# A change to a kernel

A Trainium2 kernel in raw Bass. Each change is traced through the code before it is run; then its result is given, and at the end why.

## The inputs

From the reference program:

~~~python
D_MODEL = 1024
BATCH = 1
SEQ = 512
DEPTH = 2
CTX_LEN = 256
GRID_W = 64
HEAD_DIM = 64
N_GROUPS = 4
GROUP_HEADS = D_MODEL // (N_GROUPS * HEAD_DIM)
GW = GROUP_HEADS * HEAD_DIM
D_MIX = N_GROUPS * GW
DIFF_HALF = HEAD_DIM // 2
Q_BLOCK = 128
ROPE_BASE = 10000.0
DECAY_LORA = 64
ICLR_LORA = 64
GATE_LORA = 128
RWKV_GN_EPS = 64e-5
RWKV_COLS = 3 * GW + 2 * DECAY_LORA + 2 * ICLR_LORA + GATE_LORA
GDN_CONV = 3
GDN_CHUNK = 64
GDN_COLS = 4 * GW + 4 * GROUP_HEADS
WIN_H = 8
WIN_W = 16
ATTN_COLS = 3 * GW
IN_COLS = ATTN_COLS + RWKV_COLS + GDN_COLS + ATTN_COLS
PEER_HEADS = 8
PEER_KEYS = 128
PEER_EXPERTS = PEER_KEYS * PEER_KEYS
PEER_QDIM = 256
PEER_HALF = PEER_QDIM // 2
PEER_TOPK = 16
PEER_BLOCK = 128
DN_ALPHA = (2 * DEPTH) ** 0.25
DN_BETA = (8 * DEPTH) ** -0.25
LN_EPS = 1e-5
kernel_name = 'hybrid_diffusion_parallel_groups_peer'
F32 = jnp.float32
~~~

The reference program's inputs, by name, type and shape:

~~~text
x: float32 [1, 512, 1024]
c: float32 [1, 1024]
ctx: float32 [1, 256, 1024]
c_ctx: float32 [1024]
w_ada: float32 [2, 1024, 6144]
b_ada: float32 [2, 6144]
w_in: float32 [2, 1024, 3728]
w_out: float32 [2, 1024, 1024]
ln_mix_g: float32 [2, 1024]
ln_mix_b: float32 [2, 1024]
ln_ffn_g: float32 [2, 1024]
ln_ffn_b: float32 [2, 1024]
diff_lam: float32 [2, 4, 32]
diff_norm_g: float32 [2, 64]
rwkv_mu: float32 [2, 2, 1152]
rwkv_w0: float32 [2, 2, 256]
rwkv_w2: float32 [2, 2, 64, 256]
rwkv_a0: float32 [2, 2, 256]
rwkv_a2: float32 [2, 2, 64, 256]
rwkv_g2: float32 [2, 128, 256]
rwkv_kk: float32 [2, 256]
rwkv_ka: float32 [2, 256]
rwkv_rk: float32 [2, 4, 64]
rwkv_ln_g: float32 [2, 256]
rwkv_ln_b: float32 [2, 256]
gdn_conv: float32 [2, 3, 768]
gdn_a_log: float32 [2, 2, 4]
gdn_dt_bias: float32 [2, 2, 4]
gdn_norm_g: float32 [2, 64]
nat_rpb: float32 [2, 4, 15, 31]
peer_wq: float32 [2, 1024, 2048]
peer_keys: float32 [2, 8, 2, 128, 128]
peer_u: float32 [2, 16384, 1024]
peer_v: float32 [2, 16384, 1024]
~~~

## The kernel

This version passes the check below. Parts that the changes do not touch are left out, as marked.

~~~python
from contextlib import ExitStack, contextmanager
import numpy as np
import concourse.bass as bass
import concourse.mybir as mybir
F32 = mybir.dt.float32
U32 = mybir.dt.uint32
ALU = mybir.AluOpType
ACT = mybir.ActivationFunctionType
X = mybir.AxisListType.X
P = 128
D = 1024
SEQ = 512
CTX = 256
TOK = CTX + SEQ
TILES = TOK // P
CTX_TILES = CTX // P
DEPTH = 2
GRID_W = 64
HD = 64
HEADS = 4
GW = HEADS * HD
# ... lines 22 to 31 left out
KT = D // P
# ... lines 33 to 36 left out
C = 64
CHUNKS = TOK // C
CTX_CHUNKS = CTX // C
LEVELS = (1, 2, 4, 8, 16, 32)
PH, PK, TOPK = 8, 128, 16
# ... lines 42 to 49 left out
def constants():
    c = {}
    i = np.arange(P)
    same = (i[:, None] // C) == (i[None, :] // C)
# ... lines 54 to 57 left out
    both = lambda m: np.stack([m.T, m])
# ... lines 59 to 65 left out
    rope = np.zeros((2, TOK, HD), np.float32)
    rope[0] = 1
    for part, pos in ((0, t // GRID_W), (1, t % GRID_W)):
        ang = pos.astype(np.float32)[:, None] * inv
        for half in (0, 1):
            o = 32 * half + 16 * part
            rope[0, CTX:, o:o + 8] = rope[0, CTX:, o + 8:o + 16] = np.cos(ang)
            rope[1, CTX:, o:o + 8] = -np.sin(ang)
            rope[1, CTX:, o + 8:o + 16] = np.sin(ang)
# ... lines 75 to 112 left out
def sbuf(nc, l, name, shape, dt=F32):
    return nc.sbuf_tensor(f"{name}{l}", shape, dt)
# ... lines 115 to 148 left out
def ada_stage(nc, t, s, consts, once):
    rounds = 2
    with ExitStack() as es:
# ... lines 152 to 155 left out
        row = es.enter_context(sbuf(nc, 0, "ada_rows", [P, rounds, 256]))
        ps = es.enter_context(psum(nc, 0, "ada_ps", [P, rounds, 512]))
        with stage(nc, "cond_in", "once_in", "zeroed", "bias_in", "silu_done", "round_done", "row_done", "rows_out", "w0_in", "w1_in") as \
# ... lines 159 to 189 left out
            def _(pe):
                pe.wait_ge(silu_done, 1)
                for a in range(rounds):
                    pe.wait_ge(w_in[a], 16)
                    for k in range(KT):
                        for g in range(4):
                            mm = pe.matmul(ps[32 * g:32 * g + 32, a, 0:256], cond[:, k, :], w[:, a, k, g * 256:(g + 1) * 256], start=(k == 0), stop=(k == KT - 1))
                            if k == KT - 1:
                                mm.then_inc(round_done, 1)
# ... lines 199 to 204 left out
def attention_stages(nc, l, t, s, consts):
    with ExitStack() as es:
        sb = lambda n, sh: es.enter_context(sbuf(nc, l, n, sh))
        b = {"qA": sb("at_qA", [P, 2, TOK]), "kA": sb("at_kA", [P, 2, TOK]), "qD": sb("at_qD", [P, 2, TOK]),
             "kD": sb("at_kD", [P, 2, TOK]), "vA": sb("at_vA", [P, TILES, GW]), "vD": sb("at_vD", [P, TILES, GW]),
             "lam": sb("at_lam", [P, 8]), "g": sb("at_g", [P, HD])}
        qk_stage(nc, l, t, s, b, consts)
        attend_stage(nc, l, t, s, b, consts)
def qk_stage(nc, l, t, s, b, consts):
    with ExitStack() as es:
# ... lines 215 to 218 left out
        ps = es.enter_context(psum(nc, l, "qk_ps", [P, 2, 2, 4, P]))
# ... lines 220 to 222 left out
        with stage(nc, "in0", "in1", "v_in", "lv_in", "rot_ready", "tr_done", "copied", "dots_ready", "exps_ready", "dve_step") as \
# ... lines 224 to 226 left out
            def _(sp):
                for i in range(TILES):
                    if i >= 2:
                        sp.wait_ge(tr_done, 2 * (i - 1))
                    rows = slice(p_row(i), p_row(i) + P)
                    sp.dma_start(a[i % 2][:], s["p"][rows, COL_A:COL_A + 512]).then_inc(tile_in[i % 2], 16)
                    sp.dma_start(tab[i % 2][:], t["k_rope"][i]).then_inc(tile_in[i % 2], 16)
                    sp.dma_start(d[i % 2][:], s["p"][rows, COL_D:COL_D + 512]).then_inc(tile_in[i % 2], 16)
                    if i == 1:
                        sp.dma_start(lv[:].rearrange("p a b -> p (a b)"), over_rows(t["diff_lam"][l])).then_inc(lv_in, 16)
                        sp.dma_start(b["g"][:], over_rows(t["diff_norm_g"][l])).then_inc(lv_in, 16)
                for v, col in (("vA", COL_A), ("vD", COL_D)):
                    for first, last in ((0, CTX_TILES), (CTX_TILES, TILES)):
                        sp.dma_start(b[v][:, first:last], s["p"][p_row(first):p_row(first) + (last - first) * P, col + 2 * GW:col + 3 * GW]
                                     .rearrange("(i p) n -> p i n", p=P)).then_inc(v_in, 16)
                sp.wait_ge(v_in, 64)
            @block.vector
            def _(v):
                link = chained(v, dve_step)
                for i in range(TILES):
                    u = i % 2
                    v.wait_ge(tile_in[u], 48 * (i // 2 + 1))
                    if i >= 2:
                        v.wait_ge(tr_done, 2 * (i - 1))
                    v.tensor_tensor(rot[u][:].rearrange("p (h e) -> p h e", h=8), a[u][:].rearrange("p (h e) -> p h e", h=8), over_heads(tab[u][:, 0]), ALU.mult)
                    for x in range(2):
                        mul = v.tensor_tensor(pairs(t2[u][:])[:, :, :, x], pairs(a[u][:])[:, :, :, 1 - x], over_heads(table(tab[u][:, 1])[:, :, x]), ALU.mult)
                    link(mul)
                    v.tensor_tensor(rot[u][:], rot[u][:], t2[u][:], ALU.add).then_inc(rot_ready, 1)
                v.wait_ge(lv_in, 32)
                for k in range(2):
                    link(v.tensor_tensor(pr[:, k, :], lv[:, 2 * k, :], lv[:, 2 * k + 1, :], ALU.mult))
                v.tensor_reduce(lam[:, 2:4], pr[:], X, ALU.add).then_inc(dots_ready, 1)
                v.wait_ge(exps_ready, 1)
                link(v.tensor_tensor(lam[:, 6:7], lam[:, 4:5], lam[:, 5:6], ALU.subtract))
                link(v.tensor_tensor(lam[:, 0:1], lam[:, 6:7], consts["layer"][:, 0:1], ALU.add))
                link(v.tensor_scalar(b["g"][:], b["g"][:], consts["layer"][:, 1:2], None, ALU.mult))
            @block.tensor
            def _(pe):
                for i in range(TILES):
                    u = i % 2
                    pe.wait_ge(tile_in[u], 48 * (i // 2 + 1))
                    if i >= 2:
                        pe.wait_ge(copied, 4 * (i - 1))
                    for k in range(4):
                        tr = pe.transpose(ps[:, u, 1, k, :], d[u][:, k * P:(k + 1) * P], consts["ident"][:])
                    tr.then_inc(tr_done, 1)
                    pe.wait_ge(rot_ready, i + 1)
                    for k in range(4):
                        tr = pe.transpose(ps[:, u, 0, k, :], rot[u][:, k * P:(k + 1) * P], consts["ident"][:])
                    tr.then_inc(tr_done, 1)
            @block.scalar
            def _(act):
                for i in range(TILES):
                    cols = slice(i * P, (i + 1) * P)
                    for n, (bank, q, k) in enumerate(((1, "qD", "kD"), (0, "qA", "kA"))):
                        act.wait_ge(tr_done, 2 * i + n + 1)
                        act.activation(b[q][:, :, cols], ps[:, i % 2, bank, 0:2], ACT.Copy, scale=HD ** -0.5 if q == "qD" else 1.0).then_inc(copied, 1)
                        act.activation(b[k][:, :, cols], ps[:, i % 2, bank, 2:4], ACT.Copy).then_inc(copied, 1)
                act.wait_ge(dots_ready, 1)
                act.activation(lam[:, 4:6], lam[:, 2:4], ACT.Exp).then_inc(exps_ready, 1)
def attend_stage(nc, l, t, s, b, consts):
    tiles = list(range(CTX_TILES, TILES)) + (list(range(CTX_TILES)) if l + 1 < DEPTH else [])
    pairs = [(i, h) for i in tiles for h in range(HEADS)]
    NX, NT = len(pairs), len(tiles)
    keys_of = lambda x: TOK if pairs[x][0] >= CTX_TILES else CTX
    groups_of = lambda x: ((0, 3), (3, 6)) if keys_of(x) == TOK else ((0, 2),)
    turns = [(x, g, k) for x in range(NX) for g in range(2) for k in range(len(groups_of(x)))]
    turn_at = {job: n for n, job in enumerate(turns)}
    BATCHES = ((0, NT - 2), (NT - 2, NT)) if NT > 4 else ((0, NT - 1), (NT - 1, NT))
    SCALE_A = 32 ** -0.5
    with ExitStack() as es:
        sb = lambda n, sh: es.enter_context(sbuf(nc, l, "at_" + n, sh))
        eA, eD = [[sb(f"{n}{u}", sh) for u in range(2)] for n, sh in (("eA", [P, 2, TOK]), ("eD", [P, TOK]))]
        pA, pD = [[sb(f"{n}{u}", [P, TOK]) for u in range(2)] for n in ("pA", "pD")]
        ptA, ptD = [[sb(f"{n}{u}", [P, TILES, P]) for u in range(2)] for n in ("ptA", "ptD")]
        sA, sD = [[sb(f"{n}{u}", [P, 4, 2]) for u in range(2)] for n in ("sA", "sD")]
        bias = [sb(f"bias{u}", [P, HEADS, SEQ]) for u in range(2)]
        o, sq, r = sb("o", [P, TILES, 2, GW]), sb("sq", [P, TILES, GW]), sb("r", [P, 3, TILES * HEADS])
        later = LATER if l == 0 else []
# ... lines 307 to 316 stand in the diff
                (block, scoreA_done, scoreD_done, expA_done, expD_done, maxA_ready, maxD_ready, probsA_ready, probsD_ready, bias0_in, bias1_in,
                 bias_used, turned, pt_ready, av_done, o_kept, sq_ready, root_done, o_ready, o_gone, dve_step,
                 zeroed, ab_in, aw0_in, aw1_in, ada_done, ada_kept, ada_gone):
            bias_in = (bias0_in, bias1_in)
            rounds_of = lambda ll: len([m for m in later if m[0] == ll])
            def store_rows(eng, ll, g):
                first, a0 = len([m for m in later if m[0] < ll]), [a for n, a in later if n == ll][0]
                for k in range(2):
                    eng.dma_start(ada_columns(s["mods"][ll][k:k + 1, :])[:, g, a0:], arow[32 * g + k:32 * g + k + 1, first:first + rounds_of(ll)]).then_inc(ada_gone, 16)
            @block.sync
            def _(sp):
                def load_bias(n):
                    if tiles[n] >= CTX_TILES:
                        if n >= 2:
                            sp.wait_ge(bias_used, HEADS * (n - 1))
                        sp.dma_start(bias[n % 2][:], t["bias"][l, tiles[n] - CTX_TILES]).then_inc(bias_in[n % 2], 16)
                def store(n, col, g):
                    sp.dma_start(s["y"][tiles[n] * P:(tiles[n] + 1) * P, col:col + GW], o[:, n, g]).then_inc(o_gone, 16)
                def load_ada(m):
                    if m >= 2:
                        sp.wait_ge(ada_done, 4 * (m - 1))
                    ll, a = later[m]
                    sp.dma_start(aw[:, m % 2], t["w_ada"][ll].rearrange("(k p) n -> p k n", p=P)[:, :, a * 1024:(a + 1) * 1024]).then_inc((aw0_in, aw1_in)[m % 2], 16)
                load_bias(0)
                if later:
                    sp.dma_start(cond[:], s["cond"]).then_inc(ab_in, 16)
                    sp.wait_ge(zeroed, 1)
                    for ll in range(DEPTH):
                        mine = [m for m in range(len(later)) if later[m][0] == ll]
                        a0 = later[mine[0]][1]
                        for g in range(4):
                            sp.dma_start(arow[ada_rows(g), mine[0]:mine[-1] + 1],
                                         ada_columns(t["b_ada"][ll].unsqueeze(0))[:, g, a0:].to_broadcast([2, len(mine), 256])).then_inc(ab_in, 16)
                for m in range(min(2, len(later))):
                    load_ada(m)
                load_bias(1)
                loaded = 2
                for n in range(NT):
                    while loaded < len(later) and ADA_AT[loaded - 2] < HEADS * (n + 1):
                        load_ada(loaded)
                        loaded += 1
                    if n + 2 < NT:
                        load_bias(n + 2)
                    sp.wait_ge(o_kept, n + 1)
                    store(n, 3 * GW, 1)
                    if later and n == ROWS_AT:
                        sp.wait_ge(ada_kept, rounds_of(0))
                        for g in range(4):
                            store_rows(sp, 0, g)
                for m, (first, end) in enumerate(BATCHES):
                    sp.wait_ge(o_ready, m + 1)
                    for n in range(first, end):
                        store(n, 0, 0)
                if later:
                    assert loaded == len(later)
                    sp.wait_ge(ada_kept, len(later))
                    for g in range(2):
                        store_rows(sp, 1, g)
                    sp.wait_ge(ada_gone, 16 * 8 * DEPTH)
                sp.wait_ge(o_gone, 32 * NT)
            @block.gpsimd
            def _(pool):
                if later:
                    pool.memset(arow[:], 0.0).then_inc(zeroed, 1)
            @block.tensor
            def _(pe):
                def score_A(x):
# ... lines 384 to 396 stand in the diff
                    if x:
                        pe.wait_ge(expD_done, x)
                    for c0 in range(0, keys_of(x), 512):
                        c1 = min(keys_of(x), c0 + 512)
                        mm = pe.matmul(slotD[:, c0:c1], b["qD"][at:at + 64, h // 2, i * P:(i + 1) * P], b["kD"][at:at + 64, h // 2, c0:c1], start=True, stop=True)
                    mm.then_inc(scoreD_done, 1)
# ... lines 403 to 413 stand in the diff
                    pe.wait_ge(pt_ready, turn_at[(x, g, len(groups_of(x)) - 1)] + 1)
                    if h == 0 and g == 0 and x:
                        pe.wait_ge(o_kept, x // HEADS)
                    pt, v = (ptA, ptD)[g][x % 2], b[("vA", "vD")[g]]
                    nk = keys_of(x) // P
                    for kt in range(nk):
                        mm = pe.matmul(ps[:, OUT, g * GW + h * HD:g * GW + (h + 1) * HD], pt[:, kt, :], v[:, kt, h * HD:(h + 1) * HD], start=(kt == 0), stop=(kt == nk - 1))
                    mm.then_inc(av_done, 1)
                def ada_round(m):
                    if m == 0:
                        pe.wait_ge(ab_in, 16 * (1 + 4 * DEPTH))
                    pe.wait_ge((aw0_in, aw1_in)[m % 2], 16 * (m // 2 + 1))
                    for k in range(KT):
                        for g in range(4):
                            mm = pe.matmul(ada_out[32 * g:32 * g + 32], cond[:, k, :], aw[:, m % 2, k, g * 256:(g + 1) * 256], start=(k == 0), stop=(k == KT - 1))
                            if k == KT - 1:
                                mm.then_inc(ada_done, 1)
                def warm_up():
                    for n in range(WARM):
                        pe.matmul(ps[:, OUT, :], consts["ident"][:], b["kA"][:, 0, 0:512], start=True, stop=True)
                score_A(0)
                score_D(0)
                if not later:
                    warm_up()
                for x in range(NX + 1):
                    if x:
                        turn(x - 1, 1, 0)
                        weigh(x - 1, 0)
                        if len(groups_of(x - 1)) == 2:
                            turn(x - 1, 1, 1)
                    if x + 1 < NX:
                        score_A(x + 1)
                    if x:
                        weigh(x - 1, 1)
                    if x < NX:
                        turn(x, 0, 0)
                        if later and x in ADA_AT:
                            pe.wait_ge(expD_done, x + 1)
                            ada_round(ADA_AT.index(x))
                        if x + 1 < NX:
                            score_D(x + 1)
                        if len(groups_of(x)) == 2:
                            turn(x, 0, 1)
            @block.scalar
            def _(act):
                def exp_A(x):
                    act.wait_ge(maxA_ready, x + 1)
                    if x >= 2:
                        act.wait_ge(probsA_ready, x - 1)
                    for u in range(2):
                        act.activation(eA[x % 2][:, u, 0:keys_of(x)], slotsA[:, u, 0:keys_of(x)], ACT.Exp, bias=sA[x % 2][:, 1, u:u + 1], scale=SCALE_A,
                                       accum_out=sA[x % 2][:, 2, u:u + 1]).then_inc(expA_done, 1)
                def exp_D(x):
                    act.wait_ge(maxD_ready, x + 1)
                    if x >= 2:
                        act.wait_ge(probsD_ready, x - 1)
                    act.activation(eD[x % 2][:, 0:keys_of(x)], slotD[:, 0:keys_of(x)], ACT.Exp, bias=sD[x % 2][:, 1, 0:1], scale=1.0,
                                   accum_out=sD[x % 2][:, 2, 0:1]).then_inc(expD_done, 1)
                def keep_turned(x, g):
                    if x >= 2:
# ... lines 474 to 480 stand in the diff
                    act.activation(r[:, 1, first * HEADS:end * HEADS], r[:, 0, first * HEADS:end * HEADS], ACT.Sqrt).then_inc(root_done, 1)
                for x in range(NX + 1):
                    if x < NX:
                        exp_A(x)
                    if x:
                        keep_turned(x - 1, 1)
                    if x < NX:
                        exp_D(x)
                        keep_turned(x, 0)
                    if x == HEADS * BATCHES[0][1] + 1:
                        root(0)
                root(1)
                if later:
                    act.wait_ge(ada_kept, len(later))
                    for g in range(2, 4):
                        store_rows(act, 1, g)
            @block.vector
            def _(v):
                link = chained(v, dve_step)
                def max_A(x):
                    st, nk = sA[x % 2], keys_of(x)
                    v.wait_ge(scoreA_done, 2 * x + 2)
                    if x >= 2:
                        v.wait_ge(expA_done, 2 * (x - 1))
                    link(v.tensor_reduce(st[:, 0, :], slotsA[:, :, 0:nk], X, ALU.max))
                    v.tensor_scalar(st[:, 1, :], st[:, 0, :], -SCALE_A, None, ALU.mult).then_inc(maxA_ready, 1)
                def max_D(x):
                    i, h = pairs[x]
                    st, nk, n = sD[x % 2], keys_of(x), x // HEADS
                    v.wait_ge(scoreD_done, x + 1)
                    if x >= 2:
                        v.wait_ge(expD_done, x - 1)
                    if i >= CTX_TILES:
                        v.wait_ge(bias_in[n % 2], 16 * (n // 2 + 1))
                        v.tensor_tensor(slotD[:, CTX:nk], slotD[:, CTX:nk], bias[n % 2][:, h, :], ALU.add).then_inc(bias_used, 1)
                        v.wait_ge(bias_used, x + 1)
                    if later and x - 1 in ADA_AT:
                        m = ADA_AT.index(x - 1)
                        v.wait_ge(ada_done, 4 * (m + 1))
                        v.tensor_tensor(arow[:, m], ada_out, arow[:, m], ALU.add).then_inc(ada_kept, 1)
                    link(v.tensor_reduce(st[:, 0, 0:1], slotD[:, 0:nk], X, ALU.max))
                    v.tensor_scalar(st[:, 1, 0:1], st[:, 0, 0:1], -1.0, None, ALU.mult).then_inc(maxD_ready, 1)
                def probs_A(x):
                    st, nk, e = sA[x % 2], keys_of(x), eA[x % 2]
                    v.wait_ge(expA_done, 2 * x + 2)
                    if x >= 2:
                        v.wait_ge(turned, turn_at[(x - 2, 0, len(groups_of(x - 2)) - 1)] + 1)
                    link(v.reciprocal(st[:, 3, :], st[:, 2, :]))
                    link(v.tensor_scalar(e[:, 1, 0:nk], e[:, 1, 0:nk], st[:, 3, 1:2], b["lam"][:, 0:1], ALU.mult, ALU.mult))
                    v.scalar_tensor_tensor(pA[x % 2][:, 0:nk], e[:, 0, 0:nk], st[:, 3, 0:1], e[:, 1, 0:nk], ALU.mult, ALU.subtract).then_inc(probsA_ready, 1)
                def probs_D(x):
                    st, nk = sD[x % 2], keys_of(x)
                    v.wait_ge(expD_done, x + 1)
                    if x >= 2:
                        v.wait_ge(turned, turn_at[(x - 2, 1, len(groups_of(x - 2)) - 1)] + 1)
                    link(v.reciprocal(st[:, 3, 0:1], st[:, 2, 0:1]))
                    v.tensor_scalar(pD[x % 2][:, 0:nk], eD[x % 2][:, 0:nk], st[:, 3, 0:1], None, ALU.mult).then_inc(probsD_ready, 1)
                def keep_out(n):
                    v.wait_ge(av_done, 2 * HEADS * (n + 1))
                    v.tensor_copy(o[:, n].rearrange("p g e -> p (g e)"), ps[:, OUT, :]).then_inc(o_kept, 1)
                def squares(m):
                    first, end = BATCHES[m]
                    cols = slice(first * HEADS, end * HEADS)
                    v.wait_ge(o_kept, end)
                    link(v.tensor_tensor(sq[:, first:end], o[:, first:end, 0], o[:, first:end, 0], ALU.mult))
                    link(v.tensor_reduce(r[:, 2, cols], sq[:, first:end].rearrange("p n (h e) -> p (n h) e", e=HD), X, ALU.add))
                    v.tensor_scalar(r[:, 0, cols], r[:, 2, cols], 1.0 / HD, NORM_EPS, ALU.mult, ALU.add).then_inc(sq_ready, 1)
                def normed(m):
                    first, end = BATCHES[m]
                    cols = slice(first * HEADS, end * HEADS)
                    heads = lambda x: x.rearrange("p n (h e) -> p n h e", e=HD)
                    v.wait_ge(root_done, m + 1)
                    link(v.reciprocal(r[:, 2, cols], r[:, 1, cols]))
                    link(v.tensor_tensor(heads(sq[:, first:end]), heads(o[:, first:end, 0]),
                                         r[:, 2, cols].rearrange("p (n h) -> p n h", h=HEADS).unsqueeze(3).to_broadcast([P, end - first, HEADS, HD]), ALU.mult))
                    v.tensor_tensor(o[:, first:end, 0].rearrange("p n (h e) -> p n h e", e=HD), heads(sq[:, first:end]),
                                    b["g"][:].unsqueeze(1).unsqueeze(1).to_broadcast([P, end - first, HEADS, HD]), ALU.mult).then_inc(o_ready, 1)
                for x in range(NX + 2):
                    if x >= 2 and x % HEADS == 1:
                        keep_out((x - 2) // HEADS)
# ... lines 561 to 589 left out
def read_columns(l, i, col, wide):
    first, end = col, col + wide
    if l + 1 == DEPTH and i < CTX_TILES:
        for a, b in UNREAD:
            if a <= first < b:
                first = min(b, end)
            if a < end <= b:
                end = max(a, first)
    return first - col, end - col
# ... lines 599 to 601 left out
    for tiles in ((0, 1), (2, 3), (4, 5)):
# ... lines 603 to 611 left out
def inflow_stage(nc, l, t, s, consts):
# ... lines 613 to 616 left out
    chunk_of = lambda job: (SCAN_CHUNKS if job[0] == "scan" else ATTN_CHUNKS)[job[2]]
    products = [r for r, job in enumerate(jobs) if job[0] != "norm"]
# ... lines 619 to 621 left out
    norm_job = {job[1:]: r for r, job in enumerate(jobs) if job[0] == "norm"}
# ... lines 623 to 625 left out
    with ExitStack() as es:
        sb = lambda n, sh: es.enter_context(sbuf(nc, l, "pp_" + n, sh))
        uT, w = sb("uT", [P, KT, TOK]), [sb(f"win{u}", [P, KT, WCHUNK]) for u in range(2)]
# ... lines 629 to 645 left out
        ps = es.enter_context(psum(nc, l, "pp_ps", [P, 8, 512]))
        RING_AT, TURN, RAW_W, RAW_A, GSUMS = 4, 0, 1, 2, 3
# ... lines 648 to 656 left out
        with stage(nc, *names, pool_dmas=True) as (block, *sems):
# ... lines 658 to 737 left out
            def _(pe):
                def turn(r):
                    i, half = jobs[r][1:]
                    pe.wait_ge(u_ready, i + 1)
                    for k in range(4):
                        kk_ = 4 * half + k
                        tr = pe.transpose(ps[:, RING_AT + r % 4, k * P:(k + 1) * P], h[i % 2][:, kk_ * P:(kk_ + 1) * P], consts["ident"][:])
                    tr.then_inc(ring_done, 1)
                def product(r):
# ... lines 747 to 750 left out
                    for k in range(KT):
                        mm = pe.matmul(ps[:, RING_AT + r % 4, lo:hi], uT[:, k, i * P:(i + 1) * P], w[load % 2][:, k, lo:hi], start=(k == 0), stop=(k == KT - 1))
                    mm.then_inc(ring_done, 1)
                def turn_low(i):
# ... lines 755 to 757 left out
                    for n, src in enumerate((low[:, 0], f[:, 3 * GW + P:3 * GW + 2 * P], low[:, 1])):
                        tr = pe.transpose(ps[:, TURN, n * P:(n + 1) * P], src, consts["ident"][:])
                    tr.then_inc(low_done, 1)
                def widen(i):
# ... lines 762 to 769 left out
                    pe.matmul(ps[:, TURN, 0:GW], lowT[:, 2], g2[:], start=True, stop=True).then_inc(raw_done, 1)
                def sum_gates(i):
# ... lines 772 to 774 left out
                    for d in range(2):
                        pe.matmul(ps[:, GSUMS, d * HEADS:(d + 1) * HEADS], consts["sums"][:, d, :], g[:, d * HEADS:(d + 1) * HEADS], start=True, stop=True)
                    pe.matmul(ps[:, GSUMS, ND:2 * ND], consts["sums"][:, 2, :], g, start=True, stop=True).then_inc(gsums_done, 1)
                def sum_decays(i):
                    pe.wait_ge(gates_ready, 2 * i + 1)
                    for d in range(2):
                        mm = pe.matmul(ps[:, RAW_W, d * GW:(d + 1) * GW], consts["sums"][:, d, :], sg[:, d], start=True, stop=True)
                    mm.then_inc(sums_done, 1)
                    pe.wait_ge(raw_ready, 2 * i + 2)
                    pe.matmul(ps[:, RAW_A, :], consts["sums"][:, 2, :], flat(sg), start=True, stop=True).then_inc(sums_done, 1)
                for r in range(len(jobs) + 8):
# ... lines 786 to 789 left out
                    for i, at in enumerate(PREP_AT):
                        if r == at + 2:
                            turn_low(i)
                        if r == at + 3:
                            widen(i)
                        if r == at + 4:
# ... lines 796 to 798 left out
            def _(act):
# ... lines 800 to 802 left out
                def keep(r):
                    act.wait_ge(ring_done, r + 1)
                    if jobs[r][0] == "norm":
                        i, half = jobs[r][1:]
                        act.activation(uT[:, 4 * half:4 * half + 4, i * P:(i + 1) * P], ps[:, RING_AT + r % 4].rearrange("p (k n) -> p k n", k=4), ACT.Copy).then_inc(ring_kept, 1)
# ... lines 808 to 813 left out
                    act.activation(o[m % NO][:, lo:hi], ps[:, RING_AT + r % 4, lo:hi], ACT.Copy).then_inc(ring_kept, 1)
# ... lines 815 to 838 left out
                def gates(i):
                    act.wait_ge(low_done, i + 1)
                    act.activation(lowT[:], ps[:, TURN, 0:3 * P].rearrange("p (a b) -> p a b", a=3), ACT.Copy).then_inc(lowT_ready, 1)
# ... lines 842 to 846 left out
                def sigmoids(i):
# ... lines 848 to 854 left out
                    act.activation(post[:, i % 2, 1], ps[:, TURN, 0:GW], ACT.Copy).then_inc(g_copied, 1)
# ... lines 856 to 871 left out
                for r in range(len(jobs) + 8):
# ... lines 873 to 875 left out
                    for i, at in enumerate(PREP_AT):
                        if r == at + 2:
                            lows(i)
                        if r == at + 4:
                            sigmoids(i)
                        if r == at + 5:
# ... lines 882 to 884 left out
                    for i, at in enumerate(PREP_AT):
# ... lines 886 to 889 left out
                        if r == at + 1:
                            squash(i)
                        if r == at + 2:
# ... lines 893 to 898 left out
            def _(v):
# ... lines 900 to 910 left out
                def prepare(i):
# ... lines 912 to 981 left out
                    for d in range(2):
# ... lines 983 to 985 left out
                        last = v.tensor_tensor(quantity(out, d, 3), heads_of(e_in[:, d]), heads_of(r), ALU.mult)
# ... lines 987 to 997 left out
                    for d in range(2):
                        hs = slice(d * HEADS, (d + 1) * HEADS)
                        for n, (src, by) in enumerate(((gk, bg), (gk, beta), (gk, None), (gq, None), (gq, egc), (gk, egap), (gval, beta))):
                            if by is None:
                                last = v.tensor_copy(quantity(gout, d, n), heads_of(src))
                            else:
                                last = v.tensor_tensor(quantity(gout, d, n), heads_of(src), heads_bc(by[:, hs]), ALU.mult)
# ... lines 1005 to 1019 left out
def chunk_stage(nc, l, t, s, wq, consts):
# ... lines 1021 to 1023 left out
    with ExitStack() as es:
# ... lines 1025 to 1030 left out
        at = [sb(f"at{k}", [P, N4, C]) for k in range(2)]
# ... lines 1032 to 1041 left out
        ps = es.enter_context(psum(nc, l, "ch_ps", [P, 8, 2, N4, C]))
        A_BANKS, B_BANK, S_BANK, O_BANK = (0, 1, 2), (3, 4), (5, 6), 7
# ... lines 1044 to 1058 left out
        with stage(nc, *names, *[f"nat_in{u}" for u in range(SLOTS_IN)]) as (block, *sems):
# ... lines 1060 to 1118 left out
            def _(pool):
# ... lines 1120 to 1122 left out
                for c in range(CHUNKS):
                    for lev in range(6):
                        for k in range(2):
# ... lines 1126 to 1129 left out
                            pool.tensor_tensor(by_pair(m[k][c % 2][:, lev]), by_pair(at[k][:]), over_pairs(joins[:, lev]), ALU.mult).then_inc(m_ready, 1)
            @block.tensor
            def _(pe):
                ident = lambda b: consts["ident"][b * C:(b + 1) * C, b * C:(b + 1) * C]
# ... lines 1134 to 1136 left out
                unit = lambda n, b: ident(b)
                def products(out, *terms):
                    for head in heads:
                        for i, (left, right) in enumerate(terms):
                            mm = pe.matmul(out(*head), left(*head), right(*head), start=(i == 0), stop=(i == len(terms) - 1))
                    return mm
                def output_term(j, left, right, first=False, last=False):
                    for n, b in heads:
                        mm = pe.matmul(of(ps[:, O_BANK, j])(n, b), left(n, b), right(n, b), start=(first and n == 0), stop=(last and n == N4 - 1))
                    return mm
                def turn(c, g):
# ... lines 1148 to 1159 left out
                    for j, (k, q) in enumerate(PAIRS[g]):
                        tr = products(of(ps[:, A_BANKS[(0, 2, 0, 2, 1)[g]], j]), (natural(c, k, q), unit))
                    tr.then_inc(t_done, 1)
                def differences(c):
# ... lines 1164 to 1166 left out
                    pe.matmul(ps[:, A_BANKS[1], 0].rearrange("p n c -> p (n c)"), consts["sums"][:, 2, :],
# ... lines 1168 to 1283 left out
            def _(act):
                def keep_turned(c, g):
# ... lines 1286 to 1288 left out
                    act.activation(tp[g][c % 3][:], ps[:, A_BANKS[(0, 2, 0, 2, 1)[g]], 0:len(PAIRS[g])], ACT.Copy).then_inc(t_copied, 1)
                def keep_xy(c, lev):
                    for k in range(2):
                        act.wait_ge(xy_done[k], STEPS * c + lev)
                        act.activation(xy[k][:], ps[:, B_BANK[k]], ACT.Copy).then_inc(xy_ready[k], 1)
# ... lines 1294 to 1302 left out
                def keep_right(c):
                    act.wait_ge(rhs_done, 2 * c + 1)
                    act.activation(rhs[0][:], ps[:, S_BANK[0], 0], ACT.Copy).then_inc(rhs_ready[0], 1)
                def keep_solution(c):
                    act.wait_ge(n_done, 2 * c + 1)
                    act.activation(nn[0][:], ps[:, S_BANK[0], 0], ACT.Copy, scale=-1.0).then_inc(nn_ready[0], 1)
                def keep_outputs(c):
                    if c in kept:
# ... lines 1311 to 1314 left out
                        act.activation(oo[n % 2][:], ps[:, O_BANK], ACT.Copy).then_inc(o_ready, 1)
# ... lines 1316 to 1349 left out
            def _(v):
# ... lines 1351 to 1369 left out
                def near_decayed(c):
# ... lines 1371 to 1373 left out
                    v.tensor_copy(at[0][:], ps[:, A_BANKS[1], 0]).then_inc(at0_ready, 1)
                    v.wait_ge(dd_ready, 2 * c + 1)
                    v.tensor_tensor(at[1][:], ps[:, A_BANKS[1], 1], near_dd[:], ALU.mult).then_inc(at1_ready, 1)
# ... lines 1377 to 1464 left out
def outflow_stage(nc, l, t, s, b, w, wq, consts):
    tiles = list(range(l * CTX_TILES, TILES))
# ... lines 1467 to 1469 left out
    with ExitStack() as es:
# ... lines 1471 to 1476 left out
        ps = es.enter_context(psum(nc, l, "mx_ps", [P, 8, 512]))
# ... lines 1478 to 1481 left out
        with stage(nc, *names, *ROUTE_SEMS) as (block, *sems):
# ... lines 1483 to 1485 left out
            r = {"b": b, "q": dict(zip(ROUTE_SEMS, rs)), "ps": ps, "q_banks": (2,), "s_banks": (3,), "tr_banks": (4, 5), "wq": wq,
                 "consts": consts, "first": 0, "tb_from": z[0], "mod_loads": lambda p: 1}
# ... lines 1488 to 1538 left out
            def _(pe):
                def turn_y(j):
# ... lines 1541 to 1545 left out
                    for h in range(2):
                        for k in range(4):
                            kk = 4 * h + k
                            tr = pe.transpose(ps[:, 4 + h, k * P:(k + 1) * P], y[j % 2][:, kk * P:(kk + 1) * P], consts["ident"][:])
                        tr.then_inc(turn_done, 1)
                def mix(j):
# ... lines 1552 to 1556 left out
                    for h in range(2):
                        for k in range(KT):
                            mm = pe.matmul(ps[:, mix_bank(j) + h, :], yT[j % 2][:, k, :], w[:, k, h * 512:(h + 1) * 512], start=(k == 0), stop=(k == KT - 1))
                    mm.then_inc(mix_done, 1)
# ... lines 1561 to 1575 left out
            def _(act):
# ... lines 1577 to 1582 left out
                def turned_y(j):
                    if j >= 2:
                        act.wait_ge(mix_done, j - 1)
                    for h in range(2):
                        act.wait_ge(turn_done, 2 * j + h + 1)
                        act.activation(yT[j % 2][:, 4 * h:4 * h + 4, :].rearrange("p k n -> p (k n)"), ps[:, 4 + h], ACT.Copy).then_inc(yT_ready, 1)
# ... lines 1589 to 1706 left out
RING = 8
DIAGS = 8
# ... lines 1709 to 1732 left out
def route_turn(pe, r, p):
    b, q, ps, n = r["b"], r["q"], r["ps"], p - r["first"]
# ... lines 1735 to 1737 left out
    for h in range(2):
        for k in range(4):
            kk = 4 * h + k
            tr = pe.transpose(ps[:, r["tr_banks"][h], k * P:(k + 1) * P], b["tb"][p % 2][:, kk * P:(kk + 1) * P], r["consts"]["ident"][:])
        tr.then_inc(q["tr_done"], 1)
def route_query(pe, r, p, hp):
    b, q, ps, n, banks = r["b"], r["q"], r["ps"], p - r["first"], r["q_banks"]
# ... lines 1745 to 1749 left out
    for k in range(KT):
        mm = pe.matmul(ps[:, banks[g % len(banks)], x * P:(x + 1) * P], r["wq"][:, k, hp * P:(hp + 1) * P], b["tbT"][:, k, :], start=(k == 0), stop=(k == KT - 1))
    if x == 3:
        mm.then_inc(q["q_done"], 1)
# ... lines 1754 to 1756 left out
def route_scores(pe, r, p, g):
    b, q, ps, n, banks = r["b"], r["q"], r["ps"], p - r["first"], r["s_banks"]
# ... lines 1759 to 1761 left out
    for x in range(4):
        hp = 4 * g + x
        mm = pe.matmul(ps[:, banks[g % len(banks)], x * P:(x + 1) * P], b["qT"][:, g % 2, x, :], b["keys"][:, hp * PK:(hp + 1) * PK], start=True, stop=True)
    mm.then_inc(q["s_done"], 1)
# ... lines 1766 to 1769 left out
def route_turned(act, r, p, h):
    b, q, n = r["b"], r["q"], p - r["first"]
    act.wait_ge(q["tr_done"], 2 * n + h + 1)
    act.activation(b["tbT"][:, 4 * h:4 * h + 4, :].rearrange("p k n -> p (k n)"), r["ps"][:, r["tr_banks"][h]], ACT.Copy).then_inc(q["tbT_ready"], 1)
def route_keep_queries(act, r, p, g):
# ... lines 1775 to 1778 left out
    act.activation(b["qT"][:, g % 2].rearrange("p k n -> p (k n)"), r["ps"][:, banks[g % len(banks)]], ACT.Copy).then_inc(q["q_ready"], 1)
def route_keep_scores(act, r, p, g):
# ... lines 1781 to 1784 left out
    act.activation(b["sc"][:, 4 * g:4 * g + 4, :].rearrange("p k n -> p (k n)"), r["ps"][:, banks[g % len(banks)]], ACT.Copy).then_inc(q["s_ready"], 1)
# ... lines 1786 to 1839 left out
def route_finish(v, link, r, p, hs, slot_ready, exp_ready, n):
# ... lines 1841 to 1844 left out
    link(v.tensor_scalar(i0[:, hs], i0[:, hs], r["consts"]["layer"][:, 2:3], None, ALU.add))
# ... lines 1846 to 1893 left out
def peer_stage(nc, l, t, s, b, wq, consts, out):
    tiles = list(range(l * CTX_TILES, TILES))
# ... lines 1896 to 1900 left out
    with ExitStack() as es:
# ... lines 1902 to 1908 left out
        ps = es.enter_context(psum(nc, l, "pe_ps", [P, 8, 512]))
# ... lines 1910 to 1912 left out
        with stage(nc, *names, *[f"row_in{k}" for k in range(RING)], *ROUTE_SEMS, pool_dmas=True) as (block, *sems):
            const_in, dots_done, pe_used, gelu_done, w_ready, diag_ready, res_in, gate_in, y_var, y_std, z_ready, stored = sems[:12]
            row_in, rs = sems[12:12 + RING], sems[12 + RING:]
            r = {"b": b, "q": dict(zip(ROUTE_SEMS, rs)), "ps": ps, "q_banks": (0, 1), "s_banks": (2, 3), "tr_banks": (0, 1), "wq": wq,
                 "consts": consts, "first": 1, "tb_from": None, "mod_loads": loads}
# ... lines 1918 to 1968 left out
            def _(pe):
                def weigh(n):
# ... lines 1971 to 1975 left out
                    for c in range(2):
                        mm = pe.matmul(ps[:, y_bank(p) + c, :], diag[:, n % DIAGS, :], ring[:, n % RING, D + c * 512:D + (c + 1) * 512],
                                       start=(k == 0), stop=(k == SLOTS - 1))
                    mm.then_inc(pe_used, 1)
                for step in range(N):
                    p, k = step // SLOTS, step % SLOTS
                    weigh(step)
                    if p + 1 < NT:
                        at = late(p, k)
                        if k == 16:
                            route_turn(pe, r, p + 1)
                        if at in QUERY_AT:
                            route_query(pe, r, p + 1, QUERY_AT.index(at))
                        if at in SCORE_AT:
                            route_scores(pe, r, p + 1, SCORE_AT.index(at))
            @block.scalar
            def _(act):
# ... lines 1993 to 1995 left out
                def weight(n):
# ... lines 1997 to 2001 left out
                    act.activation(wts[p % 2][:, col], wts[p % 2][:, col], ACT.Copy, scale=gates[p % 2][:, col]).then_inc(w_ready, 1)
# ... lines 2003 to 2005 left out
                    act.activation(diag[:, n % DIAGS, :], consts["ident"][:], ACT.Copy, scale=wts[p % 2][:, col]).then_inc(diag_ready, 1)
                for step in range(N):
# ... lines 2008 to 2013 left out
                    if p + 1 < NT:
                        at = late(p, k)
# ... lines 2016 to 2019 left out
                        if at - 1 in QUERY_AT[3::4]:
                            route_keep_queries(act, r, p + 1, QUERY_AT[3::4].index(at - 1))
                        if at - 1 in SCORE_AT:
                            if p == 0 and at - 1 == SCORE_AT[0]:
                                act.wait_ge(half_slot, 1)
                            route_keep_scores(act, r, p + 1, SCORE_AT.index(at - 1))
                        if at == EXPS_AT:
# ... lines 2027 to 2072 left out
def build(nc, t, out):
    with ExitStack() as es:
        dram = lambda n, s: nc.dram_tensor(n, s, F32, kind="Internal").ap()
        s = {
# ... lines 2077 to 2079 left out
            "p": dram("p_dram", (TOK + 4, IN_COLS)),
            "y": dram("y_dram", (TOK, D)),
# ... lines 2082 to 2089 left out
        consts = {}
        for name, key in (("ident", "k_ident"), ("sums", "k_sums"), ("rows", "k_rows")):
            ap = t[key]
            consts[name] = es.enter_context(nc.sbuf_tensor("c_" + name, list(ap.shape), F32))
        layer = es.enter_context(nc.sbuf_tensor("c_layer", [P, DEPTH, 4], F32))
        once = [(consts["ident"][:], t["k_ident"]), (consts["sums"][:], t["k_sums"]), (consts["rows"][:], t["k_rows"]),
# ... lines 2096 to 2098 left out
                       *[(s["p"][row:row + 1, :], t["k_zero"]) for row in (0, CTX + 1, CTX + 2, TOK + 3)],
                       *[(layer[:, l, :], t["k_layer"][l]) for l in range(DEPTH)]]
        ada_stage(nc, t, s, consts, once)
        for l in range(DEPTH):
            consts["layer"] = layer[:, l, :]
            inflow_stage(nc, l, t, s, consts)
            attention_stages(nc, l, t, s, consts)
            with sbuf(nc, l, "peer_wq", [P, KT, PH * 2 * P]) as wq, ExitStack() as kept:
                chunk_stage(nc, l, t, s, wq, consts)
                b = route_buffers(nc, l, kept)
                with sbuf(nc, l, "mix_w", [P, KT, D]) as w:
                    outflow_stage(nc, l, t, s, b, w, wq, consts)
                peer_stage(nc, l, t, s, b, wq, consts, out)
def laid_out(inputs):
# ... lines 2113 to 2117 left out
    r["ctx"] = a["ctx"].reshape(CTX, D)
# ... lines 2119 to 2144 left out
~~~

## The check

Each version is built for the chip and then run in the instruction-level simulator with its race detector on. The run must end, and the outputs must be finite and agree with the reference within bounds. A version can fail by a data race, a semaphore race, a deadlock, NaN or inf, wrong values, a read of memory that it has not written, or a refusal by the build. The simulator fills memory that was never written with NaN and refuses most reads of bytes that still belong to an earlier tile. The race detector takes semaphore waits and drains, with what follows from them, as order. Queue order serves between TensorE's matmuls and transposes, except in the row-tile case below; on another engine it does not order a compute instruction's write after an earlier compute instruction's read, whatever the distance. It also counts as data races, when nothing orders them, two engines on one PSUM bank and 32-partition quadrant, reads included; two matmuls from different row tiles of one tiling mode into one bank and quadrant; and two Pool instructions in which different Q7 cores both read or both write the same 16 partitions, the cores being counted from each operand's start partition. A wait on an engine's compute instruction covers its earlier compute instructions. Most reads of SBUF or PSUM bytes last written under another tensor's name are refused, padding included.

## Change 1, to the kernel above

~~~diff
--- before.py
+++ after.py
@@ -307,10 +307,11 @@
         if later:
             cond, aw, arow = sb("cond", [P, KT, 32]), sb("aw", [P, 2, KT, 1024]), sb("arow", [P, len(later), 256])
         ps = es.enter_context(psum(nc, l, "at_ps", [P, 8, 512]))
-        slotsA = ps[:, 0:4].rearrange("p (u a) b -> p u (a b)", u=2)
+        slotsA = ps[:, 0:3].rearrange("p a b -> p (a b)").rearrange("p (u k) -> p u k", u=2)
         slotD = ps[:, 4:6].rearrange("p a b -> p (a b)")
         ada_out = ps[:, 5, 256:512]
-        TURN, OUT = 6, 7
+        TURNS, OUT = (6, 3), 7
+        turn_bank = lambda job: TURNS[turn_at[job] % 2]
         with stage(nc, "scoreA_done", "scoreD_done", "expA_done", "expD_done", "maxA_ready", "maxD_ready", "probsA_ready", "probsD_ready", "bias0_in", "bias1_in",
                    "bias_used", "turned", "pt_ready", "av_done", "o_kept", "sq_ready", "root_done", "o_ready", "o_gone", "dve_step",
                    "zeroed", "ab_in", "aw0_in", "aw1_in", "ada_done", "ada_kept", "ada_gone") as \
@@ -384,13 +385,18 @@
                     i, h = pairs[x]
                     if x:
                         pe.wait_ge(expA_done, 2 * x)
-                    for c0 in range(0, keys_of(x), 512):
-                        c1 = min(keys_of(x), c0 + 512)
-                        for u in range(2):
-                            at = 64 * (h % 2) + 32 * u
-                            mm = pe.matmul(slotsA[:, u, c0:c1], b["qA"][at:at + 32, h // 2, i * P:(i + 1) * P], b["kA"][at:at + 32, h // 2, c0:c1], start=True, stop=True)
-                            if c1 == keys_of(x):
-                                mm.then_inc(scoreA_done, 1)
+                    def map_scores(u, c0, c1):
+                        at = 64 * (h % 2) + 32 * u
+                        return pe.matmul(slotsA[:, u, c0:c1], b["qA"][at:at + 32, h // 2, i * P:(i + 1) * P], b["kA"][at:at + 32, h // 2, c0:c1], start=True, stop=True)
+                    if keys_of(x) == TOK:
+                        map_scores(0, 0, 512)
+                        map_scores(1, 256, TOK)
+                        map_scores(0, 512, TOK).then_inc(scoreA_done, 1)
+                        pe.wait_ge(scoreA_done, 2 * x + 1)
+                        map_scores(1, 0, 256).then_inc(scoreA_done, 1)
+                    else:
+                        map_scores(0, 0, CTX).then_inc(scoreA_done, 1)
+                        map_scores(1, 0, CTX).then_inc(scoreA_done, 1)
                 def score_D(x):
                     i, h = pairs[x]
                     at = 64 * (h % 2)
@@ -403,11 +409,11 @@
                 def turn(x, g, k):
                     n = turn_at[(x, g, k)]
                     pe.wait_ge((probsA_ready, probsD_ready)[g], x + 1)
-                    if n:
-                        pe.wait_ge(pt_ready, n)
+                    if n >= 2:
+                        pe.wait_ge(pt_ready, n - 1)
                     first, end = groups_of(x)[k]
                     for kt in range(first, end):
-                        tr = pe.transpose(ps[:, TURN, (kt - first) * P:(kt - first + 1) * P], (pA, pD)[g][x % 2][:, kt * P:(kt + 1) * P], consts["ident"][:])
+                        tr = pe.transpose(ps[:, turn_bank((x, g, k)), (kt - first) * P:(kt - first + 1) * P], (pA, pD)[g][x % 2][:, kt * P:(kt + 1) * P], consts["ident"][:])
                     tr.then_inc(turned, 1)
                 def weigh(x, g):
                     i, h = pairs[x]
@@ -474,7 +480,7 @@
                         act.wait_ge(av_done, 2 * (x - 2) + g + 1)
                     for k, (first, end) in enumerate(groups_of(x)):
                         act.wait_ge(turned, turn_at[(x, g, k)] + 1)
-                        act.activation((ptA, ptD)[g][x % 2][:, first:end].rearrange("p k n -> p (k n)"), ps[:, TURN, 0:(end - first) * P], ACT.Copy).then_inc(pt_ready, 1)
+                        act.activation((ptA, ptD)[g][x % 2][:, first:end].rearrange("p k n -> p (k n)"), ps[:, turn_bank((x, g, k)), 0:(end - first) * P], ACT.Copy).then_inc(pt_ready, 1)
                 def root(m):
                     first, end = BATCHES[m]
                     act.wait_ge(sq_ready, m + 1)
~~~

### Trace

1. The diff, in order.
 - Hunk 1: `slotsA` shrinks from banks 0-3 to banks 0-2 as a flat view of 1536 columns split in two. `TURN` (bank 6) becomes `TURNS = (6, 3)`, selected by `turn_bank` from the parity of `turn_at`.
 - Hunk 2: `score_A` gets `map_scores`, another order of score pieces, and a PE wait on `scoreA_done`.
 - Hunk 3: `turn` waits for `pt_ready, n - 1` if `n >= 2` instead of `pt_ready, n`, and writes `turn_bank(...)`.
 - Hunk 4: `keep_turned` reads `turn_bank(...)`.

2. Bank arithmetic of `slotsA`. Each bank holds 512 fp32 columns. Map 0 has flat columns 0-767 and map 1 has 768-1535. The pieces for 768 keys are:
 - `map_scores(0, 0, 512)`: flat 0-511, bank 0.
 - `map_scores(1, 256, TOK)`: flat 1024-1535, bank 2.
 - `map_scores(0, 512, TOK)`: flat 512-767, bank 1 columns 0-255.
 - `map_scores(1, 0, 256)`: flat 768-1023, bank 1 columns 256-511.

 No matmul crosses a bank. Together they cover both maps once, so the reads `slotsA[:, :, 0:nk]` and `slotsA[:, u, 0:keys_of(x)]` find every byte written. For 256 keys, map 0 lies in bank 0 and map 1 in bank 1 columns 256-511; the readers take 0:256 of each. The view is legal: `slotD` already slices a flattened `(a b)` view, and 1536 = 2 × 768 is evenly strided.

3. Does the second `start=True` into bank 1 harm the first piece? It clears written-bits over the bank, and per the Trainium skill's PSUM page it clears bits and not data. Each score piece is one matmul with `start=True, stop=True`, and nothing accumulates later on top of columns 0-255. Values survive.

4. Do two row tiles meet in one bank? Operands start at `64 * (h % 2) + 32 * u`, so the two maps of a pair use different row tiles, and both write bank 1. The PSUM page says different row tiles must not access one bank together. Between them stand `map_scores(0, 512, TOK).then_inc(scoreA_done, 1)` and `pe.wait_ge(scoreA_done, 2 * x + 1)`.
 - x = 0: the count is 0, the third piece brings 1, and the wait asks 1.
 - x = 5: five earlier pairs leave 10, the third piece brings 11, and the wait asks 11.
 - Last full-length pair for l = 0, x = 15: 30 becomes 31, and the wait asks 31.

 No earlier increment can satisfy the wait, and the increment is attached to the matmul itself. The row-tile pair is ordered. The second piece is in bank 2 and the first in bank 0, so neither shares a bank with another row tile. The short case puts its two row tiles in banks 0 and 1.

5. Pair to pair: can `score_A(x)` meet the old row tile or a reader in bank 1? It waits `expA_done, 2 * x`, meaning both exponentials of x - 1 are complete. Those waited `maxA_ready, x`, and the DVE maximum had waited `scoreA_done, 2 * x` in turn. Thus writes, maximum and both exponentials of x - 1 precede. Sharing bank 1 adds no partial release, since PE waits for both halves.

6. Does `scoreA_done` still cover all pieces for `max_A`? The DVE waits `2 * x + 2`. The full case increments on pieces three and four; piece four is last in issue, and the tensor engine page states matmuls complete in program order. Pieces one and two are therefore covered. The next pair's increment cannot arrive early, because it needs `expA_done`. There is one incrementing engine and counts stay exact, so no semaphore race appears. The self-wait depends only on an already issued matmul, so PE is not locked.

7. Who else touches bank 3? Previously only `slotsA` held it. Now `slotD` is banks 4-5, `ada_out` bank 5, `OUT` bank 7. Bank 3 has only the odd transposes and their copies. The previous kernel stage's use of PSUM lies outside this stage; here the first access of bank 3 is a transpose write of the columns later read.

8. Turn order. `turns` lists (x,0,0), (x,0,1), (x,1,0), (x,1,1) for full pairs. PE issues (0,0,0), (0,0,1), then in trip 1 (0,1,0), (0,1,1), then (1,0,0), (1,0,1): numbers 0, 1, 2, 3, 4, 5. `score_D` and `weigh` between them do not change this. ACT runs `keep_turned(x - 1, 1)` then `keep_turned(x, 0)`, also 0, 1, 2, 3, 4, 5. For short pairs there are two turns, one per g, in the same order. With l = 0, full pairs give 16 × 4 = 64 turns (0-63), then 8 × 2 = 16 (64-79).

9. Is the bank free on each turn?
 - n = 0 uses bank 6, n = 1 bank 3; neither had a previous turn.
 - n = 2, bank 6: waits `pt_ready >= 1`, so copy 0 is done.
 - n = 3, bank 3: waits 2, copies 0 and 1 done.
 - n = 64, bank 6: waits 63, copies 0-62 done, 62 being the previous user of the bank.
 - n = 79, bank 3: waits 78, copies 0-77 done, 77 being its previous user.

 While PE writes turn n, ACT may read turn n - 1, which lies in the other bank. No collision remains.

10. Do the counts on `turned` still name the right transpose? Two turns can now be outstanding. ACT waits `turned >= n + 1`; PE alone increments and completes in order, so this implies job n finished. A further turn n + 1 only raises the value and uses the other bank. DVE's wait for the last turn of x - 2 before overwriting `pA`/`pD` has the same meaning.

11. Did the old, stronger wait protect anything else? `weigh(x, g)` reads `ptA`/`ptD` and carries its own wait for `turn_at[last] + 1`. The copy's overwrite of those buffers waits `av_done, 2 * (x - 2) + g + 1`. Bank 7 is released through `o_kept`. None depended on the removed step.

12. Can the order stall? The turn wait is weaker by one, ACT's order is unchanged, and the self-wait always resolves. Printed uses of `TURN` in this function are all replaced; lines 561 to 589 are left out and are not judged. No SBUF grows.

13. Weighing: the riskiest new access is `map_scores(1, 0, 256)` into bank 1 beside map 0's row tile; `pe.wait_ge(scoreA_done, 2 * x + 1)` closes it. The alternating transposes are closed by `pe.wait_ge(pt_ready, n - 1)`. The forecast is that this version passes.

Verdict before the run: it passes the check (chance of passing: 93 in 100).

### Result

The version passed the check. It also gave the right result on a Trainium2 chip.

## Why change 1 passed

A near version failed with a data race:

~~~text
PsumBankConflict: PSUM bank conflict (core 0): PE WRITE(at_ps0) and the earlier PE WRITE(at_ps0) both use PSUM bank 1, partitions 0-31, and nothing orders them: the earlier instruction is PE instruction #666 and engine PE is only synchronized with PE instructions through #664. PSUM collision: two Tensor Engine matmuls from different row tiles (stationary operands at SBUF partitions 0 and 32, tiling mode 32x128) write the same PSUM bank quadrant (partitions 0-127 and 0-127) without ordering. The PE array runs different row tiles of one tiling mode concurrently; on trn2 this is NRT error 1004 (PSUM_COLLISION) at 4 or more fp32 columns per matmul and silently wrong sums at 1-2 columns.
[cut]
~~~

From that version to this one:

~~~diff
--- before.py
+++ after.py
@@ -309,5 +309,4 @@
         ps = es.enter_context(psum(nc, l, "at_ps", [P, 8, 512]))
         slotsA = ps[:, 0:3].rearrange("p a b -> p (a b)").rearrange("p (u k) -> p u k", u=2)
-        in_banks = lambda x, u: [(c0, min(c1, keys_of(x))) for c0, c1 in (((0, 512), (512, TOK)), ((0, 256), (256, TOK)))[u] if c0 < keys_of(x)]
         slotD = ps[:, 4:6].rearrange("p a b -> p (a b)")
         ada_out = ps[:, 5, 256:512]
@@ -387,10 +386,16 @@
                     if x:
                         pe.wait_ge(expA_done, 2 * x)
-                    for u in range(2):
-                        for c0, c1 in in_banks(x, u):
-                            at = 64 * (h % 2) + 32 * u
-                            mm = pe.matmul(slotsA[:, u, c0:c1], b["qA"][at:at + 32, h // 2, i * P:(i + 1) * P], b["kA"][at:at + 32, h // 2, c0:c1], start=True, stop=True)
-                            if c1 == keys_of(x):
-                                mm.then_inc(scoreA_done, 1)
+                    def map_scores(u, c0, c1):
+                        at = 64 * (h % 2) + 32 * u
+                        return pe.matmul(slotsA[:, u, c0:c1], b["qA"][at:at + 32, h // 2, i * P:(i + 1) * P], b["kA"][at:at + 32, h // 2, c0:c1], start=True, stop=True)
+                    if keys_of(x) == TOK:
+                        map_scores(0, 0, 512)
+                        map_scores(1, 256, TOK)
+                        map_scores(0, 512, TOK).then_inc(scoreA_done, 1)
+                        pe.wait_ge(scoreA_done, 2 * x + 1)
+                        map_scores(1, 0, 256).then_inc(scoreA_done, 1)
+                    else:
+                        map_scores(0, 0, CTX).then_inc(scoreA_done, 1)
+                        map_scores(1, 0, CTX).then_inc(scoreA_done, 1)
                 def score_D(x):
                     i, h = pairs[x]
~~~

Map 0 takes flat columns 0-767 and map 1 takes 768-1535, so PSUM bank 1 holds the tail of map 0 and the head of map 1. Their stationary operands start 32 partitions apart (`at = 64 * (h % 2) + 32 * u`), so two row tiles write one bank and all its quadrants.

The rule comes from both the message and the Trainium skill's PSUM page: such writes need real order, and TensorE queue order does not count.

The near version issued, for u = 0, columns 0-512 and 512-768, then for u = 1, 0-256. The two bank 1 writes were adjacent, with no wait between them. The message names bank 1, stationary operands at partitions 0 and 32, and the earlier PE instruction #666 with PE synchronized only through #664. That fits `map_scores(0, 512, TOK)` against `map_scores(1, 0, 256)` of an even head.

Here `map_scores(0, 512, TOK).then_inc(scoreA_done, 1)` precedes `pe.wait_ge(scoreA_done, 2 * x + 1)`. The count stands at 2x before that increment, so only the completed tail can satisfy the wait. The second `start=True` clears written-bits, not data. Pair to pair, `pe.wait_ge(expA_done, 2 * x)` orders reuse. Short pairs use banks 0 and 1 separately. Alternating turns in banks 6 and 3 are freed by `pe.wait_ge(pt_ready, n - 1)`.

The trace in hindsight. The forecast was right. Step 4 decided it: it found two row tiles in bank 1 and closed the pair with the self-wait, with counts 0 to 1, 10 to 11 and 30 to 31, all of which recount correctly. Steps 8 and 9 also hold: 64 turns of full pairs, 16 of short ones, and waits of 1, 2, 63 and 78 for turns 2, 3, 64 and 79. The near run confirms that this adjacency is a fault without the wait. Step 12 left lines 561 to 589 unjudged, and the pass leaves no doubt there for the simulator; the separate chip run gave the right result.

To carry over. When matmul outputs are packed more tightly in PSUM, list which row tile writes each bank; where two row tiles of one tiling mode share a bank and quadrant, find between them an explicit drain or a wait whose count cannot be reached before the first matmul has completed.
